# A change to a kernel

A Trainium2 kernel in raw Bass. Each change is traced through the code before it is run; then its result is given, and at the end why.

## The inputs

From the reference program:

~~~python
D_MODEL = 1024
BATCH = 1
SEQ = 256
DEPTH = 1
CHUNK = 64
GLA_HEADS = 4
GLA_DK = 64
GLA_DV = 128
GLA_GATE_RANK = 16
GLA_TAU = 16.0
ATT_HEADS = 8
ATT_DH = 64
IDX_HEADS = 8
IDX_DH = 32
TOPK_MAX = 256
Q_BLOCK = CHUNK
REL_BUCKETS = 32
REL_MAX_DIST = 128
N_GROUPS = 4
EXPERTS_PER_GROUP = 8
N_EXPERTS = N_GROUPS * EXPERTS_PER_GROUP
EXPERT_TOPK = 2
D_EXPERT = 128
EPS = 1e-6
GLA_QK_W = GLA_HEADS * GLA_DK
GLA_V_W = GLA_HEADS * GLA_DV
ATT_W = ATT_HEADS * ATT_DH
IDX_Q_W = IDX_HEADS * IDX_DH
SPLITS = (GLA_QK_W, GLA_QK_W, GLA_V_W, GLA_V_W, GLA_GATE_RANK, ATT_W, ATT_W, ATT_W, IDX_Q_W, IDX_DH, IDX_HEADS, D_MODEL, D_MODEL)
D_IN = 2 * GLA_QK_W + 2 * GLA_V_W + GLA_GATE_RANK + 3 * ATT_W + IDX_Q_W + IDX_DH + IDX_HEADS + 2 * D_MODEL
DEPTH_2 = 2
N_A_LAYERS = DEPTH_2 // 2
N_B_LAYERS = DEPTH_2 - N_A_LAYERS
D_FF = 2816
D_RNN = 1344
N_LRU_BLOCKS = 16
LRU_BLOCK = D_RNN // N_LRU_BLOCKS
CONV_WIDTH = 4
LRU_C = 8.0
N_HEADS = 16
HEAD_DIM = 64
Q_BLOCK_2 = 128
def setup_inputs(seed=0):
    out = dict(first_inputs(seed))
    for name, value in second_inputs(seed + 1).items():
        if name != "x":
            out[name + "_2"] = value
    return out
def setup_inputs(seed=0):
    import zlib
    import numpy as np
    out = dict(_drawn_inputs(seed))
    spreads = {}
    factors = {'g_gla': 4.161,
     'g_q': 8.0,
     'g_k': 8.0,
     'b_re': 8.0,
     'rg_b_a_2': 21.656,
     'rg_b_x_2': 8.0,
     'rel_bias': 3.267,
     'b_rg': 6.391,
     'ffn1_post_g_2': 2.727,
     'ffn2_post_g_2': 3.395,
     'kv_norm_g_2': 2.914}
    for name, (base, spread) in spreads.items():
        noise = np.random.default_rng([zlib.crc32(name.encode()), seed]).standard_normal(out[name].shape)
        drawn = base * np.exp(spread * noise) if base else spread * noise
        out[name] = jnp.asarray(drawn.astype(out[name].dtype))
    for name, factor in factors.items():
        out[name] = (out[name] * factor).astype(out[name].dtype)
    return out
~~~

## The kernel

This version passes the check below. Parts that the changes do not touch are left out, as marked.

~~~python
from contextlib import ExitStack
import numpy as np
import concourse.bass as bass
from concourse import mybir
F32 = mybir.dt.float32
F32R = mybir.dt.float32r
I32 = mybir.dt.int32
ALU = mybir.AluOpType
ACT = mybir.ActivationFunctionType
AX_X = mybir.AxisListType.X
P = 128
D = 1024
T = 256
NT = T // P
KT = D // P
CH = 64
EPS = 1e-6
RING = 6
# ... lines 19 to 27 left out
RNN = 1344
NB, BW = 16, 84
RB, RN, RG = 112, 3, 4
BAND = ((0, 168), (0, 336), (112, 336))
BAND_AT = (0, 168, 448)
# ... lines 33 to 38 left out
for _name, _w in (("ident", 128), ("eps", 1), ("tri", 128), ("half", 2), ("adm", 384), ("causal", 256),
# ... lines 40 to 44 left out
def shape_constants():
    c = np.zeros((P, CN), np.float32)
    def put(name, a):
        lo, hi = CONST[name]
# ... lines 49 to 53 left out
    put("half", (p // CH == np.arange(2)[None, :]).astype(np.float32))
# ... lines 55 to 61 left out
    for at in (0, 32, 64, 96):
        pick[at:at + 16] = np.eye(16)
# ... lines 64 to 84 left out
class Plan:
    def __init__(self):
        self.fills, self.real, self.start = [0] * RING, [], {}
    def phase(self, name, real):
        self.start[name] = len(self.real)
        for r in real:
            i = len(self.real)
            self.fills[i % RING] += r
            self.real.append(self.fills[i % RING] if r else 0)
# ... lines 94 to 121 left out
def two_blocks(nc, A, consts, out):
    with ExitStack() as ctx:
# ... lines 124 to 127 left out
        def over(name, cols, dt, home, at, parts=P):
            return nc.alloc_sbuf_tensor_at(name, [parts] + list(cols), dt, offset=base[home] + 4 * at)
        def sem(name):
            return ctx.enter_context(nc.semaphore(name))
        ps = ctx.enter_context(nc.psum_tensor("ps", [P, 8, 512], F32))
        raw = sb("raw", [RING, PIECE])
        w_hi = sb("w_hi", [RING, PIECE], F32R)
        w_lo = sb("w_lo", [RING, PIECE], F32R)
        x_res = sb("x_res", [NT, D])
        diag = sb("diag", [NT, P])
        rb = sb("rb", [T])
        xT_both = sb("xT_both", [2, KT, T], F32R)
        xT_hi, xT_lo = xT_both[:, 0], xT_both[:, 1]
        hid_hi = sb("hid_hi", [2, T], F32R)
        hid_lo = sb("hid_lo", [2, T], F32R)
        hid_sil = sb("hid_sil", [4, T])
        hid, sil = hid_sil[:, 0:2, :], hid_sil[:, 2:4, :]
# ... lines 145 to 154 left out
        raw_in = [sem(f"raw_in{i}") for i in range(RING)]
        hi_done = sem("hi_done")
        lo_done = sem("lo_done")
        used = sem("used")
# ... lines 159 to 171 left out
        kq_evicted = sem("kq_evicted")
# ... lines 173 to 186 left out
        dve_chain = sem("dve_chain")
# ... lines 188 to 197 left out
        def ar(at, n, parts=P):
            return arena[0:parts, at:at + n]
        small_at = [0]
        def sm(n):
            at = small_at[0]
            small_at[0] += n
            assert small_at[0] <= 880
            return at
# ... lines 206 to 229 left out
        def s_(at, n=1, parts=P):
            return small[0:parts, at:at + n]
# ... lines 232 to 272 left out
        recp = hid_sil[:].rearrange("p a t -> p (a t)")[0:RB, 0:RN * 260].rearrange("p (b c) -> p b c", b=RN)
# ... lines 274 to 287 left out
        m_hi = [(m01_hi, m01_hi, xT_hi, xT_hi)[g][0:RB, RN * (g % 2):RN * (g % 2) + RN, :] for g in range(RG)]
        m_lo = [(m01_lo, m01_lo, xT_lo, xT_lo)[g][0:RB, RN * (g % 2):RN * (g % 2) + RN, :] for g in range(RG)]
        RG_PIECES = [(c, k0, kn) for c, (_, cw) in enumerate(RG_CHUNKS) for k0, kn in k_groups(cw)]
        FK = 66
        fk = ar(0, 16 * T, FK).rearrange("p (h t) -> p h t", h=16)
        fq = ar(4096, 16 * T, FK).rearrange("p (h t) -> p h t", h=16)
# ... lines 294 to 299 left out
        XT = {n: (xT_hi, xT_lo) for n in range(9)}
# ... lines 301 to 345 left out
        def _(sp):
            def piece(i, dst, src, w=None, slot_i=None):
                if w is not None:
                    sp.wait_ge(lo_done, w)
                elif i >= RING:
                    sp.wait_ge(lo_done, i - RING + 1)
                s = (i if slot_i is None else slot_i) % RING
                sp.dma_start(dst(s), src).then_inc(raw_in[s], 16)
# ... lines 354 to 365 left out
            def feed_forward(ph, n):
# ... lines 367 to 377 left out
                if ph == "moe":
                    for f in range(4):
                        at = b + (0, 3, 5, 7)[f]
                        piece(at, square, col_piece(ph, wg, f))
                        piece(at + 1, square, col_piece(ph, wu, f))
# ... lines 383 to 387 left out
                with sp.Fori(2 if ph == "moe" else 1, n // 2) as g:
                    w = [sp.snap(g * 6 + (b + j - RING + 1)) for j in range(6)]
# ... lines 390 to 440 left out
        def _(pool):
            n = [0]
            def load(dst, src):
                pool.dma_start(dst, src, allow_slow_non_contiguous=True).then_inc(small_in, 16)
# ... lines 445 to 463 left out
            for at, name in ((S_CONVB, "rg_conv_b_2"), (S_LAM, "rg_lambda_2"), (S_BA, "rg_b_a_2"), (S_BX, "rg_b_x_2")):
                load(s_(at, RT, RB), A[name][0].rearrange("(b p) -> p b", p=RB))
# ... lines 466 to 481 left out
            for j in range(6):
# ... lines 483 to 485 left out
                if j == 3:
                    pool.wait_ge(sig("fc_ok"), 1)
                    pool.dma_start(fk[64:65, :, :], fn).then_inc(sig("fk_rows"), 16)
                    pool.dma_start(fk[65:66, :, :], C("rows", 16)).then_inc(sig("fk_rows"), 16)
                if j == 4:
                    pool.wait_ge(used, PLAN.start["q"])
                    pool.dma_start(fq[64:65, :, :], C("rows", 16)).then_inc(sig("fq_rows"), 16)
                    pool.dma_start(fq[65:66, :, :], fc).then_inc(sig("fq_rows"), 16)
                if j == 0:
# ... lines 495 to 497 left out
                    for name, w in (("rg_w_a_2", rg_wa), ("rg_w_x_2", rg_wx)):
                        v = A[name][0].rearrange("(g b) i o -> b i g o", b=4)
                        for blk in range(4):
                            for i in range(RN):
                                lo_, hi_ = max(blk * BW, i * RB), min((blk + 1) * BW, (i + 1) * RB)
                                if lo_ < hi_:
                                    at = BAND_AT[i] + blk * BW - BAND[i][0]
                                    pool.dma_start(w[lo_ - i * RB:hi_ - i * RB, :, at:at + BW],
# ... lines 506 to 510 left out
        def _(pe):
            def mm3(o, a_hi, a_lo, b_hi, b_lo, start, stop):
                pe.matmul(o, a_hi, b_hi, start=start, stop=False)
                pe.matmul(o, a_hi, b_lo, start=False, stop=False)
                return pe.matmul(o, a_lo, b_hi, start=False, stop=stop)
# ... lines 516 to 547 left out
            def token_major(i, bank, k0, kn, cw, first, last, kslot=None, xT=(xT_hi, xT_lo)):
                s = i % RING
                pe.wait_ge(lo_done, i + 1)
                hi, lo = slot_view(w_hi, s, kn, cw), slot_view(w_lo, s, kn, cw)
                for k in range(kn):
                    ks = (k0 + k) if kslot is None else kslot + k
                    for t in range(NT):
                        c = slice(t * P, (t + 1) * P)
                        m = mm3(bank(t), xT[0][:, ks, c], xT[1][:, ks, c], hi[:, k, :], lo[:, k, :],
# ... lines 557 to 563 left out
            def channel_major(s, o, step, xT=(xT_hi, xT_lo)):
                hi, lo = slot_view(w_hi, s, KT, P), slot_view(w_lo, s, KT, P)
                for k in range(KT):
                    m = mm3(o, hi[:, k, :], lo[:, k, :], xT[0][:, k, :], xT[1][:, k, :], k == 0, k == KT - 1)
                m.then_inc(used, step)
            def channel_major_wide(s, bank, step, both):
                hi, lo = slot_view(w_hi, s, KT, P), slot_view(w_lo, s, KT, P)
                o = ps[:, bank, :].rearrange("p (a t) -> p a t", a=2)
                for k in range(KT):
                    if k == KT - 1:
                        pe.matmul(ps[:, bank, 0:T], lo[:, k, :], both[:, 0, k, :], start=False, stop=False)
                    m = pe.matmul(o, hi[:, k, :], both[:, :, k, :], start=k == 0, stop=k == KT - 1)
                    if k < KT - 1:
                        pe.matmul(ps[:, bank, 0:T], lo[:, k, :], both[:, 0, k, :], start=False, stop=False)
                m.then_inc(used, step)
            def first_pair(n, i, outs, steps):
                views = [(slot_view(w_hi, (i + z) % RING, KT, P), slot_view(w_lo, (i + z) % RING, KT, P)) for z in range(2)]
# ... lines 581 to 587 left out
                for g in range(2):
                    pe.wait_ge(norm_hi, 4 * n + 3 + g)
                    for z, (hi, lo) in enumerate(views):
                        for k in range(4 * g, 4 * g + 4):
                            pe.matmul(outs[z], hi[:, k, :], xT_hi[:, k, :], start=k == 0, stop=False)
                            pe.matmul(outs[z], lo[:, k, :], xT_hi[:, k, :], start=False, stop=False)
                pe.wait_ge(xT_ready, 4 * (n + 1))
                for z, (hi, lo) in enumerate(views):
                    for k in range(KT):
                        m = pe.matmul(outs[z], hi[:, k, :], xT_lo[:, k, :], start=False, stop=k == KT - 1)
                    m.then_inc(used, steps[z])
            def feed_forward(ph, n, begin, between, after_second=None, both=xT_both, norm_n=None):
                b = PLAN.start[ph]
                c0 = HID0[ph]
                def up(f, i, par, between=None):
                    s = (b + 3 * par) % RING
                    pe.wait_ge(lo_done, i + 1)
                    channel_major_wide(s, 4 + par, 1, both)
# ... lines 606 to 608 left out
                    channel_major_wide((s + 1) % RING, 6 + par, 1, both)
                def up_narrow(i, par, step):
                    s = (b + 3 * par) % RING
                    xT = (both[:, 0], both[:, 1])
                    pe.wait_ge(lo_done, i + 1)
                    channel_major(s, ps[:, 4 + par, 0:T], 1, xT)
                    pe.wait_ge(lo_done, i + 2)
                    channel_major((s + 1) % RING, ps[:, 6 + par, 0:T], step, xT)
                def down(hc, i, par, first, last, s=None, tiles=range(NT)):
                    if s is None:
                        s = (b + 3 * (1 - par) + 2) % RING
                    pe.wait_ge(hid_ready, hc)
                    pe.wait_ge(lo_done, i + 1)
                    for t in tiles:
                        c = slice(t * P, (t + 1) * P)
                        for h in range(2):
                            r = slice(h * WID, (h + 1) * WID)
                            m = mm3(ps[:, 2 * t + h, :], hid_hi[:, par, c], hid_lo[:, par, c],
                                    w_hi[:, s, r], w_lo[:, s, r], first, last)
                    m.then_inc(used if 1 in tiles else sig("half_down") if not last else y0_done, 1)
                if ph == "moe":
                    begin()
                    for f in range(3):
                        down(c0 + f + 1, b + 9 + f, f % 2, f == 0, False, s=(b + 9 + f) % RING)
# ... lines 633 to 649 left out
                s = (b + 3 * n) % RING
# ... lines 651 to 679 left out
            for t in range(NT):
                pe.wait_ge(xT_ready, 2 * t + 2)
                for i, (k0, kn) in enumerate(A_KS):
                    pe.wait_ge(lo_done, i + 1)
                    hi, lo = slot_view(w_hi, i, kn, A_W), slot_view(w_lo, i, kn, A_W)
                    for k in range(kn):
                        c = (slice(None), k0 + k, slice(t * P, (t + 1) * P))
                        m = mm3(ps[:, t, 0:A_W], xT_hi[c], xT_lo[c], hi[:, k, :], lo[:, k, :], k0 + k == 0, k0 + k == KT - 1)
# ... lines 688 to 729 left out
            for a2 in range(2):
                for t in range(NT):
                    at = 4 * a2 + 2 * t
                    m = pe.matmul(ps[:, 7, at:at + 2], la[:, t, a2 * P:(a2 + 1) * P], C("half"), start=True, stop=True)
# ... lines 734 to 810 left out
            def branch(j):
# ... lines 812 to 815 left out
                token_major(PLAN.start["branch"] + j, lambda t: ps[:, bank + t, :], k0, 2, WID, k0 == 0, k0 == 2,
                            kslot=4 * z + k0, xT=((og_hi, og_lo), (xT_hi, xT_lo))[z])
# ... lines 818 to 848 left out
            def out_half(k, t):
                i = PLAN.start["out"] + k
                s = i % RING
                c = slice(t * P, (t + 1) * P)
                pe.wait_ge(lo_done, i + 1)
                for h in range(2):
                    r = slice(h * WID, (h + 1) * WID)
                    m = mm3(ps[:, 2 * t + h, :], xT_hi[:, k, c], xT_lo[:, k, c], w_hi[:, s, r], w_lo[:, s, r],
# ... lines 857 to 882 left out
            def moe_begin():
                b = PLAN.start["moe"]
                views = [(slot_view(w_hi, (b + z) % RING, KT, P), slot_view(w_lo, (b + z) % RING, KT, P)) for z in range(2)]
# ... lines 886 to 892 left out
                def rounded(g):
                    for z, (hi, lo) in enumerate(views):
                        for k in range(4 * g, 4 * g + 4):
                            pe.matmul(ps[:, z, 0:T], hi[:, k, :], xT_hi[:, k, :], start=k == 0, stop=False)
                            pe.matmul(ps[:, z, 0:T], lo[:, k, :], xT_hi[:, k, :], start=False, stop=False)
                for g in range(2):
                    pe.wait_ge(norm_hi, 4 + 3 + g)
                    for k in range(4 * g, 4 * g + 4):
                        routed(k, xT_hi, wr_hi, k == 0, False)
                        routed(k, xT_hi, wr_lo, False, False)
# ... lines 903 to 905 left out
                for k in range(KT):
                    m = routed(k, xT_lo, wr_hi, False, k == KT - 1)
# ... lines 908 to 910 left out
                for z, (hi, lo) in enumerate(views):
                    for k in range(KT):
                        m = pe.matmul(ps[:, z, 0:T], hi[:, k, :], xT_lo[:, k, :], start=False, stop=k == KT - 1)
                    m.then_inc(used, (1, PLAN.step(b + 1))[z])
                def one_up(i, bank):
                    pe.wait_ge(lo_done, i + 1)
                    channel_major(i % RING, ps[:, bank, 0:T], 1)
# ... lines 918 to 948 left out
            def rec_transposes(g):
# ... lines 950 to 952 left out
                for j in range(RN):
                    at = RNN + (RN * g + j) * RB
                    for t in range(NT):
                        m = pe.transpose(ps[0:RB, 4 + j // 2, (j % 2) * T + t * P:(j % 2) * T + (t + 1) * P],
                                         gx[:, t, at:at + RB], ident)
                m.then_inc(sig("rec_ps"), 1)
            def gate_transposes(g):
# ... lines 960 to 964 left out
                for j in range(RN):
                    at = (RN * g + j) * RB
                    for t in range(NT):
                        m = pe.transpose(ps[0:RB, 6 + j // 2, (j % 2) * T + t * P:(j % 2) * T + (t + 1) * P],
                                         gx[:, t, at:at + RB], ident)
                m.then_inc(sig("gateT_ps"), 1)
            def rg_gates(g):
# ... lines 972 to 974 left out
                for z, w, ready in ((0, rg_wa, "r_ps"), (1, rg_wx, "i_ps")):
# ... lines 976 to 979 left out
                    for j in range(RN):
                        terms = ((0, 1), (1, 0, 2), (2, 1))[j]
                        for i in terms:
                            c1 = min(BAND[i][1], (j + 1) * RB)
                            at = BAND_AT[i] + j * RB - BAND[i][0]
                            m = pe.matmul(ps[0:c1 - j * RB, 4 + 2 * z + j // 2, (j % 2) * T:(j % 2 + 1) * T],
                                          w[:, g, at:at + c1 - j * RB], cv[:, i, :], start=i == j, stop=i == terms[-1])
                    m.then_inc(sig(ready), 1)
            def rg_out(g, tiles=range(RN), tokens=range(NT), last=False):
                pe.wait_ge(sig("rgm_ok"), g + 1)
                for j in tiles:
                    b = RN * g + j
                    i = PLAN.start["rgout"] + b
                    s = i % RING
                    pe.wait_ge(lo_done, i + 1)
                    for t in tokens:
                        c = slice(t * P, (t + 1) * P)
                        for h in range(2):
                            r = slice(h * WID, (h + 1) * WID)
                            m = mm3(ps[:, 2 * t + h, :], m_hi[g][:, j, c], m_lo[g][:, j, c],
                                    w_hi[0:RB, s, r], w_lo[0:RB, s, r], b == 0, b == RT - 1)
                    if 1 in tokens:
                        m.then_inc(used, 1)
                if last:
                    m.then_inc(y0_done, 1)
            def rg_in(first, last):
                for q in range(first, last + 1):
                    c, k0, kn = RG_PIECES[q]
                    cw = RG_CHUNKS[c][1]
                    if c >= 2 and k0 == 0:
                        pe.wait_ge(evicted, EV_RG + c - 1)
                    token_major(PLAN.start["rgin"] + q, lambda t: ps[:, 2 * (c % 2) + t, 0:cw], k0, kn, cw,
                                k0 == 0, k0 + kn == KT)
            views = [(slot_view(w_hi, (PLAN.start["rgin"] + q) % RING, 2, WID),
                      slot_view(w_lo, (PLAN.start["rgin"] + q) % RING, 2, WID)) for q in range(4)]
            def rounded(t, g):
                pe.wait_ge(norm_hi, 4 * 3 + 2 * t + g + 1)
                for q in (2 * g, 2 * g + 1):
                    pe.wait_ge(lo_done, PLAN.start["rgin"] + q + 1)
                    for k in range(2):
                        for w in views[q]:
                            pe.matmul(ps[:, t, :], xT_hi[:, 2 * q + k, t * P:(t + 1) * P], w[:, k, :],
                                      start=q == 0 and k == 0 and w is views[q][0], stop=False)
            norm_tile(3, 0)
            keep_warm(WARM[3][1], 7)
            rounded(0, 0)
            for g in range(2):
                norm_group(3, 1, g)
            rounded(1, 0)
            rounded(0, 1)
            rounded(1, 1)
            for t in range(NT):
                pe.wait_ge(xT_ready, 4 * 3 + 2 * t + 2)
                for q in range(4):
                    for k in range(2):
                        m = pe.matmul(ps[:, t, :], xT_lo[:, 2 * q + k, t * P:(t + 1) * P], views[q][0][:, k, :],
                                      start=False, stop=q == 3 and k == 1)
                    if t:
                        m.then_inc(used, 1)
            rg_in(4, 4)
            rec_transposes(0)
            rg_in(5, 8)
            rg_gates(0)
            rg_in(9, 9)
            rec_transposes(1)
            rg_in(10, 13)
            rg_gates(1)
            rg_in(14, 17)
            gate_transposes(0)
            rec_transposes(2)
            rg_in(18, 19)
            rg_gates(2)
            rg_in(20, 20)
            gate_transposes(1)
            rec_transposes(3)
            rg_in(21, 21)
            pe.wait_ge(evicted, EV_RG + 5)
            rg_out(0, tokens=(0,))
            pe.wait_ge(evicted, EV_RG + 6)
            rg_out(0, tokens=(1,))
            rg_gates(3)
            rg_out(1, (0,))
            gate_transposes(2)
            rg_out(1, (1, 2))
            gate_transposes(3)
            rg_out(2)
            rg_out(3, tokens=(0,), last=True)
            rg_out(3, tokens=(1,))
            feed_forward("ffn1", FT, None, lambda: spread(4, 3), norm_n=4)
            b = PLAN.start["kv"]
            first_pair(5, b, (ps[:, 0, 0:T], ps[:, 1, 0:T]), (1, 1))
            spread(5, 7)
            for j in range(2, 8):
# ... lines 1073 to 1079 stand in the diff
                m = mm3(ps[0:16, 4, 0:T], wf_hi[:, k, :], wf_lo[:, k, :], xT_hi[:, k, :], xT_lo[:, k, :],
                        k == 0, k == KT - 1)
            m.then_inc(sig("f_ps"), 1)
            pe.wait_ge(norm_rb, RB_AT[5])
            i = chunk(b + 8, lambda t: ps[:, t, :], WID)
            pe.wait_ge(sig("fz_ok"), 1)
            norm(6)
            chunk(i, lambda t: ps[:, 2 + t, :], WID)
            def values_evicted():
                pe.wait_ge(evicted, EV_RG + 6 + 2)
            pe.wait_ge(xT_ready, 28)
            feed_forward("ffn2", FT, None, None, values_evicted, x6_both)
            def q_half(j, half):
                i = PLAN.start["q"] + j
                s = i % RING
                if half == 0:
                    pe.wait_ge(lo_done, i + 1)
# ... lines 1097 to 1105 stand in the diff
                bk = 6 + h % 2
                pe.wait_ge(kq_evicted, 8 + h // 2 + 1)
                if h >= 2:
                    pe.wait_ge(sig("logit_read"), 8 + h - 1)
                for o, q, n in ((ps[:, bk, 0:P], slice(0, P), P), (ps[:, bk, P:P + T], slice(P, T), T)):
                    m = pe.matmul(o, fq[:, h, q], fk[:, h, 0:n], start=True, stop=True)
                m.then_inc(sig("logit_ps"), 1)
            def fp_transposes(h):
                pe.wait_ge(sig("prob_ok"), 16 + 2 * h + 2)
                if h:
                    pe.wait_ge(sig("pT_ok"), 8 + h)
                if h % 4 == 2 and h > 4:
                    pe.wait_ge(sig("oaT_ok"), 2 + h // 4)
                for j in range(3):
                    m = pe.transpose(ps[:, 5, j * P:(j + 1) * P], fP[:, h % 4, j * P:(j + 1) * P], ident)
                m.then_inc(sig("pT_ps"), 1)
            def fpv(h):
                pe.wait_ge(sig("pT_ok"), 8 + h + 1)
                if h % 4 == 0 and h:
                    pe.wait_ge(sig("oa_ok"), 2 + h // 4)
                v = slice(64 * h, 64 * h + 64)
                o0 = slice(64 * (h % 4), 64 * (h % 4) + 64)
                o1 = slice(256 + 64 * (h % 4), 256 + 64 * (h % 4) + 64)
                pe.matmul(ps[:, 4, o0], fPT[:, h % 4, 0:P], fv[:, 0, v], start=True, stop=True)
                pe.matmul(ps[:, 4, o1], fPT[:, h % 4, P:2 * P], fv[:, 0, v], start=True, stop=False)
                pe.matmul(ps[:, 4, o1], fPT[:, h % 4, 2 * P:3 * P], fv[:, 1, v], start=False, stop=True)\
                    .then_inc(sig("att_ps"), 1)
            def fo_transposes(b, h):
                pe.wait_ge(sig("oa_ok"), 2 + b + 1)
                pe.wait_ge(sig("pT_ok"), 8 + h)
                for k in range(2):
                    for t in range(NT):
                        m = pe.transpose(ps[:, 5, (2 * k + t) * P:(2 * k + t + 1) * P],
                                         fo[:, t, (2 * b + k) * P:(2 * b + k + 1) * P], ident)
                m.then_inc(sig("oaT_ps"), 1)
            def o_half(k, t):
                i = PLAN.start["o"] + k
                s = i % RING
                if t == 0:
                    pe.wait_ge(lo_done, i + 1)
                    pe.wait_ge(sig("oaT_ok"), 2 + k // 2 + 1)
                    if k == 0:
                        pe.wait_ge(kq_evicted, 16)
                c = slice(t * P, (t + 1) * P)
                for h in range(2):
                    r = slice(h * WID, (h + 1) * WID)
                    m = mm3(ps[:, 2 * t + h, :], oT_hi[:, k, c], oT_lo[:, k, c], w_hi[:, s, r], w_lo[:, s, r],
                            k == 0, k == KT - 1)
                if t:
                    m.then_inc(used, 1)
                elif k == KT - 1:
                    m.then_inc(y0_done, 1)
            first_pair(7, PLAN.start["q"], (ps[:, 0, 0:T], ps[:, 1, 0:T]), (1, 1))
            spread(7, 5)
            for half in range(2):
                q_half(2, half)
            q_half(3, 0)
            pe.wait_ge(sig("fk_rows"), 32)
            pe.wait_ge(sig("fq_rows"), 32)
            pe.wait_ge(norm_rb, RB_AT[7])
            fqk(0)
            fqk(1)
            for h in range(16):
                if h + 2 < 16:
                    fqk(h + 2)
                if h % 4 == 2 and h > 4:
                    fo_transposes(h // 4 - 1, h)
                if h == 0:
                    q_half(3, 1)
                elif h <= 8:
                    q_half(4 + (h - 1) // 2, (h - 1) % 2)
                else:
                    o_half((h - 9) // 2, (h - 9) % 2)
                fp_transposes(h)
                if h:
# ... lines 1181 to 1191 left out
        def _(act):
            ch = [0]
            def link(ins):
                ch[0] += 1
                ins.then_inc(act_chain, 1)
                act.wait_ge(act_chain, ch[0])
            def hi(i, cols=PIECE, parts=P):
                if i >= len(PLAN.real) or not PLAN.real[i]:
                    return
                act.wait_ge(raw_in[i % RING], 16 * PLAN.real[i])
                if i >= RING:
                    act.wait_ge(used, i - RING + 1)
                act.activation(w_hi[0:parts, i % RING, 0:cols], raw[0:parts, i % RING, 0:cols], ACT.Copy)\
# ... lines 1205 to 1244 left out
            def spread(n, bank):
                act.wait_ge(sig("rb_ps"), RB_AT[n])
                act.activation(rb[:], ps[:, bank, 0:T], ACT.Copy).then_inc(norm_rb, 1)
# ... lines 1248 to 1256 left out
            def feed_forward(ph, n):
# ... lines 1258 to 1264 left out
                with act.Fori(4 if ph == "moe" else 2, n - 2, 2) as f:
                    i0 = act.snap(f * 3 + b)
                    h8 = act.snap(f * 8)
                    for par in range(2):
                        for j in range(3):
                            off = 3 * par + 3 + j
                            s = (b + off) % RING
                            fill = 16 * PLAN.real[b + 6 + off]
                            hi_at(s, h8 + (fill - 16), i0 + (off - RING + 1))
# ... lines 1274 to 1283 left out
            def y_squares(j, w, half):
                sqrt_table()
                for t in range(NT):
                    if t == 0:
                        act.wait_ge(y0_done, half)
# ... lines 1289 to 1400 left out
            def softmax(h, logit, mins, sums, pbuf, sg, at=0):
                for t in range(NT):
                    c = slice(0, P) if t == 0 else slice(P, 3 * P)
                    act.wait_ge(sig(sg), 2 * (at + h) + t + 1)
# ... lines 1405 to 1407 left out
            def pt_copy(h, src_sg, dst, nbuf, sg, pv_sg, bank, at=0):
                act.wait_ge(sig(src_sg), at + h + 1)
                if h >= nbuf:
                    act.wait_ge(sig(pv_sg), at + h - nbuf + 1)
                act.activation(dst[:, h % nbuf, :], ps[:, bank, 0:384], ACT.Copy).then_inc(sig(sg), 1)
            def oa_split(z):
                act.wait_ge(sig("oaT_ps"), z + 1)
                act.activation(xT_hi[:, 4 + 2 * z:6 + 2 * z, :].rearrange("p k t -> p (k t)"), ps[:, 5, :], ACT.Copy)\
# ... lines 1416 to 1428 left out
            def mix_split(h):
                act.wait_ge(sig("mixT_ps"), h + 1)
                for t in range(NT):
                    act.activation(xT_hi[:, 4 * h:4 * h + 4, t * P:(t + 1) * P],
# ... lines 1433 to 1631 left out
        def _(dve):
            ch = [0]
            def link(ins):
                ch[0] += 1
                ins.then_inc(dve_chain, 1)
                dve.wait_ge(dve_chain, ch[0])
            def lo(i, cols=PIECE, parts=P):
# ... lines 1639 to 1641 left out
                s = i % RING
# ... lines 1643 to 1648 left out
            def head_rsqrt(dst, src, n, scale):
                m, t1, t2 = s_(S_TMP, n), s_(S_TMP + 32, n), s_(S_TMP + 64, n)
                link(dve.tensor_scalar(m, src, scale, EPS, ALU.mult, ALU.add))
                link(dve.tensor_scalar(t1.bitcast(I32), m.bitcast(I32), 1, None, ALU.logical_shift_right))
                link(dve.tensor_scalar(t2.bitcast(I32), t1.bitcast(I32), -1.0, 1597463007.0, ALU.mult, ALU.add))
                for j in range(3):
                    link(dve.tensor_tensor(t1, t2, t2, ALU.mult))
                    link(dve.scalar_tensor_tensor(t1, t1, -0.5, m, ALU.mult, ALU.mult))
                    if j < 2:
                        link(dve.scalar_tensor_tensor(t2, t1, 1.5, t2, ALU.add, ALU.mult))
                link(dve.scalar_tensor_tensor(dst, t1, 1.5, t2, ALU.add, ALU.mult))
            def row_rsqrt(dst, ssq, root, ssq_sem, root_sem, out_sem, count, post=1.0):
                m, y, t1 = s_(S_TMP), s_(S_TMP + 32), s_(S_TMP + 64)
                dve.wait_ge(ssq_sem, count)
                link(dve.tensor_scalar(m, ssq, 1.0 / D, EPS, ALU.mult, ALU.add))
# ... lines 1664 to 1667 left out
                dve.scalar_tensor_tensor(dst, t1, 1.5 * post, y, ALU.add, ALU.mult).then_inc(out_sem, 1)
# ... lines 1669 to 1694 left out
            def scale_gate(w_used, par, bank, both=None):
                if both is None:
                    dve.wait_ge(used, w_used)
                    dve.tensor_tensor(sil[:, par, :], ps[:, bank, 0:T], rb[:], ALU.mult).then_inc(gate_scaled, 1)
                    return
                dve.wait_ge(used, w_used)
                dve.tensor_reduce(sil[:, par, :], ps[:, bank, :].rearrange("p (a t) -> p t a", a=2), AX_X, ALU.add)\
                    .then_inc(gate_sum, 1)
                dve.wait_ge(gate_sum, both)
                dve.tensor_tensor(sil[:, par, :], sil[:, par, :], rb[:], ALU.mult).then_inc(gate_scaled, 1)
            def unweighted(f, w_used, bank):
                dve.wait_ge(silu_done, f + 1)
                dve.tensor_tensor(sil[:, f, :], sil[:, f, :], rb[:], ALU.mult).then_inc(hid_scl, 1)
# ... lines 1708 to 1718 left out
            def hidden(w_silu, w_used, par, e, cnt, cmb, bank, beside=None, both=None, free=None):
                dve.wait_ge(silu_done, w_silu)
                dve.tensor_tensor(sil[:, par, :], sil[:, par, :], rb[:], ALU.mult).then_inc(hid_scl, 1)
# ... lines 1722 to 1731 left out
                else:
                    dve.wait_ge(used, w_used)
                    dve.tensor_reduce(hid[:, par, :], ps[:, bank, :].rearrange("p (a t) -> p t a", a=2), AX_X, ALU.add)\
# ... lines 1735 to 1744 left out
            def feed_forward(ph, n, norm_n, beside=None, low=False):
# ... lines 1746 to 1787 left out
                with dve.Fori(4 if moe else 2, n - 2, 2) as f:
                    i0 = dve.snap(f * 3 + b)
                    for par in range(2):
                        for j in range(3):
                            off = 3 * par + 3 + j
                            lo_at((b + off) % RING, i0 + (off + 1))
# ... lines 1794 to 1801 left out
            def residual(w, first):
                for t in range(NT):
# ... lines 1804 to 1809 left out
                    for g in range(2):
                        r = slice(4 * g, 4 * g + 4)
                        dve.tensor_tensor(xv[:, :, :, r], yv[:, :, :, r], xv[:, :, :, r], ALU.add)\
                            .then_inc(x_ready if g else x_part, 1)
            def post_norm(j, w, y0, half):
                dve.wait_ge(post_in, 16 * (j + 1))
                post = 0.5 if half else 1.0
                m, y, t1 = s_(S_TMP), s_(S_TMP + 32), s_(S_TMP + 64)
                for t in range(NT):
# ... lines 1819 to 1828 left out
                    link(dve.tensor_scalar(m, s_(S_YSQ + 2 * t + 1), 1.0 / D, EPS, ALU.mult, ALU.add))
                    link(dve.scalar_tensor_tensor(m, s_(S_YSQ + 2 * t), 1.0 / D, m, ALU.mult, ALU.add))
# ... lines 1831 to 1834 left out
                    dve.scalar_tensor_tensor(s_(S_YR + t), t1, 1.5 * post, y, ALU.add, ALU.mult).then_inc(y_rstd, 1)
                    dve.wait_ge(y_rstd, 2 * j + t + 1)
                    dve.wait_ge(y_gained, 4 * j + 2 * t + 2)
                    if j == 5:
                        for h in range(2):
                            r = slice(h * WID, (h + 1) * WID)
                            dve.scalar_tensor_tensor(x_res[:, t, r], xn[:, t, r], s_(S_YR + t), x_res[:, t, r], ALU.mult,
                                                     ALU.add).then_inc(x_ready, 1)
                    elif t == 0:
                        dve.scalar_tensor_tensor(x_res[:, t, :], xn[:, t, :], s_(S_YR + t), x_res[:, t, :], ALU.mult, ALU.add)\
                            .then_inc(x_ready, 1)
                    else:
                        xv = x_res[:, t, :].rearrange("p (c k) -> p c k", k=KT)
                        zv = xn[:, t, :].rearrange("p (c k) -> p c k", k=KT)
                        for g in range(2):
                            r = slice(4 * g, 4 * g + 4)
                            dve.scalar_tensor_tensor(xv[:, :, r], zv[:, :, r], s_(S_YR + t), xv[:, :, r], ALU.mult, ALU.add)\
# ... lines 1852 to 1873 left out
            def scores(t, n):
# ... lines 1875 to 1877 left out
                for h in range(8):
# ... lines 1879 to 1882 left out
                    else:
                        link(dve.scalar_tensor_tensor(sc, r, w, sc, ALU.mult, ALU.add))
# ... lines 1885 to 1887 left out
                link(dve.tensor_tensor(sc, sc, adm, ALU.add))
# ... lines 1889 to 1922 left out
            for c in range(4):
                for a2 in range(2):
                    for hh in range(2):
# ... lines 1926 to 1930 left out
                        else:
                            m = dve.scalar_tensor_tensor(o, state[r, a2, c - 1, :],
                                                         small[r, S_DEC + 4 * a2 + c:S_DEC + 4 * a2 + c + 1],
                                                         u, ALU.mult, ALU.add)
# ... lines 1935 to 1950 left out
            dve.tensor_reduce(s_(S_SS, 8), sq[:, 0, :].rearrange("p (h e) -> p h e", e=P), AX_X, ALU.add)\
# ... lines 1952 to 1968 left out
            link(dve.tensor_reduce(s_(S_SS, 32), sq[:].rearrange("p t (h d) -> p (t h) d", d=64), AX_X, ALU.add))
# ... lines 1970 to 1987 left out
            def logits(h):
# ... lines 1989 to 1991 left out
                for t in range(NT):
                    c = slice(0, P) if t == 0 else slice(P, 3 * P)
                    j0 = P if t == 0 else 0
                    m = dve.tensor_tensor(prob[:, h % 4, c], ps[:, 6 + h % 2, c], bias[:, h, j0:T], ALU.add)
# ... lines 1996 to 1999 left out
                for t in range(NT):
                    c = slice(0, P) if t == 0 else slice(P, 3 * P)
                    dve.tensor_tensor_reduce(prob[:, h % 4, c], prob[:, h % 4, c], notsel[:, t, 0:(t + 1) * P], -1.0, 3.0e38,
                                             ALU.add, ALU.min, s_(S_MIN + 2 * h + t)).then_inc(sig("nl_ok"), 1)
# ... lines 2004 to 2012 left out
            def oa_remainder(z):
                dve.wait_ge(sig("oaT_hi"), z + 1)
                r = slice(4 + 2 * z, 6 + 2 * z)
                dve.tensor_tensor(xT_lo[:, r, :].rearrange("p k t -> p (k t)"), ps[:, 5, :],
                                  xT_hi[:, r, :].rearrange("p k t -> p (k t)").bitcast(F32), ALU.subtract).then_inc(sig("oaT_ok"), 1)
# ... lines 2018 to 2039 left out
            def mix(h):
# ... lines 2041 to 2045 left out
                dve.tensor_tensor(xn[:, :, r], xn[:, :, r], sq[:, :, r], ALU.add).then_inc(sig("mixed_ok"), 1)
            def mix_remainder(h):
                dve.wait_ge(sig("mixT_hi"), 2 * h + 2)
                for t in range(NT):
                    o = (slice(None), slice(4 * h, 4 * h + 4), slice(t * P, (t + 1) * P))
                    m = dve.tensor_tensor(xT_lo[o], ps[:, 6 - 2 * h + t, :].rearrange("p (k c) -> p k c", k=4),
                                          xT_hi[o].bitcast(F32), ALU.subtract)
# ... lines 2053 to 2067 left out
            for t in range(NT):
                m = dve.scalar_tensor_tensor(lg[:, t, :], ps[:, 3, 64 * t:64 * t + 36], s_(S_RSTD + t), s_(S_BR, 36),
                                             ALU.mult, ALU.add)
# ... lines 2071 to 2073 left out
            def v2(i, n, at=0):
                return rt[i][:, 0:16].rearrange("p (t c) -> p t c", t=NT)[:, :, at:at + n]
# ... lines 2076 to 2079 left out
            def first_of(dst, vals, best, prio, n, tmp, tb):
                link(dve.tensor_tensor(tmp, vals, bc(best, n), ALU.is_equal))
                link(dve.tensor_tensor(tmp, tmp, prio, ALU.mult))
                link(dve.tensor_reduce(tb, tmp, AX_X, ALU.max))
                link(dve.tensor_tensor(dst, tmp, bc(tb, n), ALU.is_equal))
            gmax, tb = rt[3][:, 0:2], rt[3][:, 8:10]
            link(dve.tensor_reduce(gmax, gl, AX_X, ALU.max))
# ... lines 2087 to 2093 left out
            for t in range(NT):
                m = dve.tensor_reduce(eg[:, t], em[:, t].rearrange("p g e -> p e g"), AX_X, ALU.add)
            link(m)
            v1, vv2 = rt[8][:, 0:2], rt[8][:, 8:10]
            link(dve.tensor_reduce(v1, eg, AX_X, ALU.max))
            o1, o2 = v2(9, 8), v2(12, 8)
            first_of(o1, eg, v1, prio8, 8, v2(13, 8), tb)
            link(dve.scalar_tensor_tensor(v2(14, 8), o1, NEG, eg, ALU.mult, ALU.add))
            link(dve.tensor_reduce(vv2, v2(14, 8), AX_X, ALU.max))
# ... lines 2103 to 2108 left out
            link(dve.tensor_scalar(w1, d, 1.0, None, ALU.add))
# ... lines 2110 to 2114 left out
            link(dve.tensor_tensor(o1, o1, o2, ALU.add))
# ... lines 2116 to 2124 left out
            def softplus():
                y, s1, s2, acc = (s_(S_SP, RT, RB), s_(S_TMP, RT, RB), s_(S_TMP + 32, RT, RB), s_(S_TMP + 64, RT, RB))
                dve.wait_ge(sig("lam_exp"), 1)
                link(dve.tensor_scalar(s2, y, 2.0, None, ALU.add))
# ... lines 2129 to 2131 left out
                link(dve.tensor_scalar(acc, s2, 2.0 / 17, 2.0 / 15, ALU.mult, ALU.add))
                for k in range(13, 0, -2):
                    link(dve.tensor_tensor(acc, acc, s2, ALU.mult))
                    link(dve.tensor_scalar(acc, acc, 2.0 / k, None, ALU.add))
                link(dve.tensor_tensor(acc, acc, s1, ALU.mult))
                link(dve.tensor_scalar(s1, s_(S_LAM, RT, RB), -1.0, 0.0, ALU.mult, ALU.max))
                link(dve.tensor_tensor(acc, acc, s1, ALU.add))
# ... lines 2139 to 2152 left out
            def conv(g):
# ... lines 2154 to 2156 left out
                for j in range(RN):
                    bl = RN * g + j
                    dve.wait_ge(dve_chain, ch[0] - RN + 1)
                    chained(dve.tensor_scalar(cv[:, j, :], recp[:, j, 0:T], s_(S_CONVW + bl, 1, RB),
                                              s_(S_CONVB + bl, 1, RB), ALU.mult, ALU.add))
                for k in range(1, 4):
                    done = ch[0] - RN
                    for j in range(RN):
                        bl = RN * g + j
                        dve.wait_ge(dve_chain, done + j + 1)
                        m = dve.scalar_tensor_tensor(cv[:, j, :], recp[:, j, k:k + T], s_(S_CONVW + RT * k + bl, 1, RB),
                                                     cv[:, j, :], ALU.mult, ALU.add)
                        if k < 3:
                            chained(m)
                m.then_inc(sig("conv_ok"), 1)
            def input_gate(g):
                dve.wait_ge(sig("conv_ok"), g + 1)
                dve.wait_ge(sig("i_done"), RN * (g + 1))
                link(dve.tensor_tensor(gi[g % 2], gi[g % 2], cv, ALU.mult))
            def one_minus(g):
                dve.wait_ge(sig("exps_ok"), g + 1)
                dve.scalar_tensor_tensor(tv, qv, 1.0, tv, ALU.add, ALU.mult).then_inc(sig("om_ok"), 1)
            def scan(g):
                dve.wait_ge(sig("sqrt_ok"), g + 1)
                link(dve.tensor_tensor(gi[g % 2], gi[g % 2], tv, ALU.mult))
                for j in range(RN):
                    dve.tensor_tensor_scan(hv[g % 2][:, j, :], av[:, j, :], gi[g % 2][:, j, :], 0.0, ALU.mult, ALU.add)\
                        .then_inc(sig("scan_ok"), 1)
            def gated(g):
                dve.wait_ge(sig("scan_ok"), RN * (g + 1))
                dve.wait_ge(sig("gateT_ps"), g + 1)
                for j in range(RN):
                    m = dve.tensor_tensor(hv[g % 2][:, j, :], ps[0:RB, 6 + j // 2, (j % 2) * T:(j % 2 + 1) * T],
                                          hv[g % 2][:, j, :], ALU.mult)
                m.then_inc(sig("mul_ok"), 1)
            def hidden_lo(g):
                dve.wait_ge(sig("rgm_hi"), g + 1)
                dve.tensor_tensor(m_lo[g], hv[g % 2], m_hi[g].bitcast(F32), ALU.subtract).then_inc(sig("rgm_ok"), 1)
            link(dve.memset(recp[:, :, 0:3], 0.0))
            rg_los(4, 8)
            conv(0)
            rg_los(9, 14)
            input_gate(0)
            conv(1)
            one_minus(0)
            rg_los(15, 16)
            scan(0)
            rg_los(17, 19)
            input_gate(1)
            gated(0)
            conv(2)
            one_minus(1)
            rg_los(20, 21)
            scan(1)
            rg_los(22, 22)
            hidden_lo(0)
            rg_los(23, 25)
            input_gate(2)
            gated(1)
            conv(3)
            one_minus(2)
            rg_los(26, 27)
            hidden_lo(1)
            scan(2)
            rg_los(28, 30)
            input_gate(3)
            gated(2)
            one_minus(3)
            hidden_lo(2)
            rg_los(31, 31)
            scan(3)
            gated(3)
            rg_los(32, 33)
            hidden_lo(3)
            lo(PLAN.start["ffn1"])
            lo(PLAN.start["ffn1"] + 1)
            post_norm(1, PLAN.start["ffn1"], 3, False)
            norm(4, ahead=(PLAN.start["ffn1"] + 3,))
            feed_forward("ffn1", FT, 4, low=True)
            post_norm(2, PLAN.start["kv"], 4, True)
            norm(5, ahead=(PLAN.start["kv"] + 2, PLAN.start["kv"] + 3))
            b = PLAN.start["kv"]
# ... lines 2239 to 2250 stand in the diff
            dve.tensor_scalar(fz, fz, s_(S_BF, 1, 16), None, ALU.add).then_inc(sig("fz_ok"), 1)
            for j in range(12, 16):
                lo(b + j)
            norm(6)
            lo(PLAN.start["ffn2"])
            lo(PLAN.start["ffn2"] + 1)
            def forget_operands():
                dve.wait_ge(sig("fl_ok"), 1)
                dve.wait_ge(sig("fz_ok"), 1)
                link(dve.tensor_scalar(fz, fz, 0.0, None, ALU.min))
                link(dve.tensor_tensor(fz, fz, fe, ALU.subtract))
                link(dve.tensor_tensor_scan(fc, C("rows", 16), fz, 0.0, ALU.mult, ALU.add))
                dve.tensor_scalar(fn, fc, -1.0, None, ALU.mult).then_inc(sig("fc_ok"), 1)
            forget_operands()
            feed_forward("ffn2", FT, 5)
            post_norm(3, PLAN.start["q"], 5, True)
            norm(7, ahead=(PLAN.start["q"] + 2, PLAN.start["q"] + 3))
# ... lines 2268 to 2276 stand in the diff
                dve.wait_ge(sig("logit_ps"), 8 + h + 1)
                if h >= 4:
                    dve.wait_ge(sig("pT_ps"), 8 + h - 3)
                for t in range(NT):
                    c = slice(0, P) if t == 0 else slice(P, 3 * P)
                    j0 = P if t == 0 else 0
                    dve.tensor_tensor_reduce(fP[:, h % 4, c], ps[:, 6 + h % 2, c], C("causal")[:, j0:T], -1.0, 3.0e38,
                                             ALU.add, ALU.min, s_(S_MIN + 2 * h + t)).then_inc(sig("nl_ok"), 1)
                dve.wait_ge(sig("nl_ok"), 16 + 2 * h + 2)
                dve.sem_inc(sig("logit_read"), 1)
            def fo_remainder(z):
                dve.wait_ge(sig("oaT_hi"), 2 + z + 1)
                dve.tensor_tensor(oT_lo[:, 2 * z:2 * z + 2, :].rearrange("p k t -> p (k t)"), ps[:, 5, :],
                                  oT_hi[:, 2 * z:2 * z + 2, :].rearrange("p k t -> p (k t)").bitcast(F32),
                                  ALU.subtract).then_inc(sig("oaT_ok"), 1)
            dve.wait_ge(norm_rb, RB_AT[7])
            q_evict(0)
            lo(b + 4)
            q_evict(1)
            mask(0)
            mask(1)
            lo(b + 5)
            q_evict(2)
            lo(b + 6)
            for h in range(16):
                if h + 2 < 16:
                    mask(h + 2)
                if h % 4 == 0 and h:
                    att_out(dve, link, h // 4 - 1)
                if h % 4 == 2 and h > 4:
                    fo_remainder(h // 4 - 1)
                if h in (0, 2, 4, 6, 8):
                    q_evict(3 + h // 2)
                if h == 0:
                    lo(b + 7)
                elif h > 1 and h % 2 == 0:
                    lo(PLAN.start["o"] + h // 2 - 1)
            lo(PLAN.start["o"] + 7)
            att_out(dve, link, 3)
            fo_remainder(3)
            lo(PLAN.start["ffn3"])
            lo(PLAN.start["ffn3"] + 1)
            post_norm(4, PLAN.start["ffn3"], 6, False)
            norm(8, ahead=(PLAN.start["ffn3"] + 3,))
            feed_forward("ffn3", FT, 8, low=True)
            post_norm(5, len(PLAN.real), 7, True)
_INS = ['x', 'g_mix', 'w_in', 'w_alpha2', 'b_alpha', 'g_gla', 'w_br_gla', 'g_q', 'g_k', 'rel_bias', 'w_br_att', 'w_out',
        'g_ffn', 'w_rg', 'b_rg', 'w_re', 'b_re', 'w_gate', 'w_up', 'w_down', 'ffn1_pre_g_2', 'ffn1_w_gate_2',
        'ffn1_w_up_2', 'ffn1_w_down_2', 'ffn1_post_g_2', 'mix_pre_g_2', 'mix_post_g_2', 'ffn2_pre_g_2',
        'ffn2_w_gate_2', 'ffn2_w_up_2', 'ffn2_w_down_2', 'ffn2_post_g_2', 'rg_w_in_2', 'rg_conv_w_2',
        'rg_conv_b_2', 'rg_w_a_2', 'rg_b_a_2', 'rg_w_x_2', 'rg_b_x_2', 'rg_lambda_2', 'rg_w_out_2', 'kv_norm_g_2',
        'w_kv_2', 'w_fgate_2', 'b_fgate_2', 'attn_w_q_2', 'attn_w_o_2']
_OUT = (1, 256, 1024)
def kernel(**inputs):
    import numpy as _np
    import concourse.bacc as _bacc
    from concourse import mybir as _mybir
    from concourse.bass_utils import run_bass_kernel_spmd as _run
    nc = _bacc.Bacc("TRN2", target_bir_lowering=False, num_devices=1)
    arrays, args = {}, {}
    for name in _INS:
        a = _np.ascontiguousarray(inputs[name])
        arrays[f"in_{name}_dram"] = a
        args[name] = nc.dram_tensor(f"in_{name}_dram", a.shape, _mybir.dt.from_np(a.dtype), kind="ExternalInput").ap()
    c = shape_constants()
    arrays["shape_constants_dram"] = c
    consts = nc.dram_tensor("shape_constants_dram", c.shape, _mybir.dt.float32, kind="ExternalInput").ap()
    out = nc.dram_tensor("out_0_dram", _OUT, _mybir.dt.float32, kind="ExternalOutput").ap()
    two_blocks(nc, args, consts, out)
    r = _run(nc, [arrays], core_ids=[0])
    return r.results[0]["out_0_dram"]
~~~

## The check

Each version is built for the chip and then run in the instruction-level simulator with its race detector on. The run must end, and the outputs must be finite and agree with the reference within bounds. A version can fail by a data race, a semaphore race, a deadlock, NaN or inf, wrong values, a read of memory that it has not written, or a refusal by the build. The simulator fills memory that was never written with NaN and refuses most reads of bytes that still belong to an earlier tile.

## Change 1, to the kernel above

~~~diff
--- before.py
+++ after.py
@@ -1073,7 +1073,7 @@
                 pe.wait_ge(lo_done, b + j + 1)
                 if j >= 4:
                     pe.wait_ge(kq_evicted, j - 3)
-                channel_major((b + j) % RING, ps[:, j % 4, 0:T], 1)
+                channel_major_wide((b + j) % RING, j % 4, 1, xT_both)
             pe.wait_ge(kq_evicted, 8)
             pe.wait_ge(sig("wf_ok"), 1)
             for k in range(KT):
@@ -1097,9 +1097,13 @@
                     if j >= 4:
                         pe.wait_ge(kq_evicted, 8 + j - 3)
                 hi, lo = slot_view(w_hi, s, KT, P), slot_view(w_lo, s, KT, P)
+                o = ps[:, j % 4, :].rearrange("p (a t) -> p a t", a=2)
+                for k in range(4 * half, 4 * half + 4 - half):
+                    pe.matmul(o, hi[:, k, :], xT_both[:, :, k, :], start=k == 0, stop=False)
                 for k in range(4 * half, 4 * half + 4):
-                    m = mm3(ps[:, j % 4, 0:T], hi[:, k, :], lo[:, k, :], xT_hi[:, k, :], xT_lo[:, k, :],
-                            k == 0, k == KT - 1)
+                    m = pe.matmul(ps[:, j % 4, 0:T], lo[:, k, :], xT_both[:, 0, k, :], start=False, stop=False)
+                if half:
+                    m = pe.matmul(o, hi[:, KT - 1, :], xT_both[:, :, KT - 1, :], start=False, stop=True)
                 if half:
                     m.then_inc(used, 1)
             def fqk(h):
@@ -2239,12 +2243,19 @@
             dve.wait_ge(sig("wf_hi"), 1)
             dve.tensor_tensor(wf_lo[:], w_f, wf_hi[:].bitcast(F32), ALU.subtract).then_inc(sig("wf_ok"), 1)
             dve.wait_ge(norm_rb, RB_AT[5])
+            kq_sum = hid_sil[:, 0, :]
+            def halves_sum(j):
+                if j < 2:
+                    return ps[:, j, 0:T]
+                link(dve.tensor_reduce(kq_sum, ps[:, j % 4, :].rearrange("p (a t) -> p t a", a=2), AX_X, ALU.add))
+                return kq_sum
             for j in range(8):
                 lo(b + 4 + j)
                 dve.wait_ge(used, b + j + 1)
+                src = halves_sum(j)
                 for e in range(2):
                     r = slice(64 * e, 64 * e + 64)
-                    m = dve.tensor_tensor(fk[0:64, 2 * j + e, :], ps[r, j % 4, 0:T], rb[r, :], ALU.mult)
+                    m = dve.tensor_tensor(fk[0:64, 2 * j + e, :], src[r, :], rb[r, :], ALU.mult)
                 m.then_inc(kq_evicted, 1)
             dve.wait_ge(sig("f_ps"), 1)
             link(dve.tensor_tensor(fz, ps[0:16, 4, 0:T], rb[0:16, :], ALU.mult))
@@ -2268,9 +2279,10 @@
             b = PLAN.start["q"]
             def q_evict(j):
                 dve.wait_ge(used, b + j + 1)
+                src = halves_sum(j)
                 for e in range(2):
                     r = slice(64 * e, 64 * e + 64)
-                    m = dve.scalar_tensor_tensor(fq[0:64, 2 * j + e, :], ps[r, j % 4, 0:T], 0.125, rb[r, :],
+                    m = dve.scalar_tensor_tensor(fq[0:64, 2 * j + e, :], src[r, :], 0.125, rb[r, :],
                                                  ALU.mult, ALU.mult)
                 m.then_inc(kq_evicted, 1)
             def mask(h):
~~~

### Trace

**Step 1. The hunks.**
- Hunk 1 (PE, key projection, j = 2..7): `channel_major` becomes `channel_major_wide` on bank `j % 4`. The output grows from columns 0:256 to the whole bank. `used` still gets 1 per j.
- Hunk 2 (PE, `q_half`): `mm3` is replaced by wide matmuls into `o` (bank `j % 4` as [2, 256]) and narrow `lo` matmuls into columns 0:256. The last wide one carries `stop` and `used`.
- Hunk 3 (DVE, key eviction): new `kq_sum = hid_sil[:, 0, :]` and `halves_sum(j)`, a linked `tensor_reduce` from PSUM for j ≥ 2. The multiplies read `src[r, :]` beside `rb[r, :]`. `dve_chain` gains increments.
- Hunk 4 (DVE, `q_evict`): the same `halves_sum` and `src`.

**Step 2. Arithmetic and flags on PE.** Does the bank hold the right sum?
- `o` is 2 × 256 = 512 fp32, one 2 KiB bank, the limit per matmul.
- Hunk 1: k = 0 starts with the wide matmul (`start=k == 0`), which writes all 512 columns. Half 0 gathers hi·xhi + lo·xhi and half 1 gathers hi·xlo. These are the three terms of `mm3`.
- Hunk 2, half 0: wide k = 0..3 with start at 0, then narrow k = 0..3.
- Hunk 2, half 1: `range(4, 7)` gives wide k = 4, 5, 6, then narrow k = 4..7, then wide k = 7 with `stop=True`. Every k appears once wide and once narrow.
- Between the halves run `fqk` (banks 6, 7), transposes (bank 5) and `fpv` (bank 4). The Trainium skill, "PSUM — Partial Sum Buffer", states that a first matmul clears bits only in its own bank, so banks 0..3 keep theirs.
- j = 0, 1 come from `first_pair` in columns 0:T, and `halves_sum` returns `ps[:, j, 0:T]` for them. The sums agree.

**Step 3. `xT_both` reads.** `xT_hi, xT_lo = xT_both[:, 0], xT_both[:, 1]`: these are the same bytes as before. `first_pair` has already passed `pe.wait_ge(xT_ready, 4 * (n + 1))` before either loop, which covers both halves.

**Step 4. Newly written columns 256:512.** Is an earlier reader still in those banks?
- Keys: j = 2, 3 take banks 2, 3. These held the ffn1 output, read whole by `post_norm(2)`, whose result feeds `norm(5)` and so `xT_ready`.
- j = 4 waits `kq_evicted >= 1` (bank 0), j = 6 waits `>= 3` (bank 2), j = 7 waits `>= 4` (bank 3).
- For j ≥ 2 the only PSUM read is the reduce. It is finished by `link` before the multiplies issue, and `kq_evicted` rides on the second multiply.
- Queries: j = 4 waits `8 + 1`, j = 7 waits `8 + 4`, and `o_half` waits 16. The banks stay guarded.

**Step 5. Semaphore counts.** `used` and `kq_evicted` keep their counts. `link` adds 6 + 6 to `ch[0]` and waits on the running value, so increments and waits stay in step. No new wait crosses engines, so no cycle forms.

**Step 6. Operands of the multiplies.** For j ≥ 2 both inputs now lie in SBUF. For e = 0 both start at partition 0. For e = 1 `kq_sum[64:128]` and `rb[64:128]` both start at 64. The Trainium skill, "VectorE: DVE Perf Modes", says the build refuses two SBUF inputs whose start partitions differ; here they are equal. The output `fk[0:64]` with an SBUF input at 64 already occurred through `rb[r, :]`. The reduce has one PSUM input and an fp32 SBUF output of shape [128, 256]. No tensor is added, so space is unchanged.

**Step 7. First write of `kq_sum`.** It aliases `hid[:, 0, :]` and `recp`. The key loop follows ffn1 and `post_norm(2)`, and the query loop follows ffn2 and `post_norm(3)`. PE's `down` reads `hid_hi` and `hid_lo`, not `hid`. The earlier readers of `hid` feed those split tensors, hence the down matmuls and `used`, which DVE has waited on. Whether another `over` or arena name shares these bytes is decided in lines left out. Each read of `kq_sum` follows its own reduce through `link`, so nothing unwritten is read.

**Step 8. Rewrite of `kq_sum` in the key loop.** One buffer serves j = 2..7. Is the write of trip j + 1 ordered after the reads of trip j?
- j = 2: `lo(b + 6)`, wait `used >= b + 3`, reduce, link, multiply e = 0 (no increment), multiply e = 1 (`kq_evicted` → 3).
- j = 3: `lo(b + 7)`, wait `used >= b + 4`, then the reduce overwrites `kq_sum`.
- DVE never waits on `kq_evicted`. The link of trip 3 waits after its reduce, not before it.
- `used >= b + 4` comes from PE's j = 3, which has no `kq_evicted` wait since j < 4.
- `lo(b + 7)` depends on ACT's `hi(b + 7)`, which waits `used >= b + 7 - 6 + 1 = b + 2`, that is PE's j = 1. That says nothing about DVE's trip 2. The body of `lo` is left out.
- j = 5 overwrites what trip 4 read (`kq_evicted` → 5). PE's j = 5 waited only for 2.
- j = 7 overwrites what trip 6 read (→ 7). PE's j = 7 waited only for 4.
- So no printed semaphore joins the reads of trip j to the write of trip j + 1. Only the DVE queue lies between them.

**Step 9. Does queue order suffice?** The Trainium skill, "VectorE: DVE Perf Modes", describes the per-op drain as a gap between starts and warns that it is no visibility fence. Its measurements concern read-after-write; on write-after-read within DVE the Trainium skill does not say. The printed code gives a sign of how such reuse is treated: `conv` waits `dve.wait_ge(dve_chain, ch[0] - RN + 1)` before rewriting `cv`, just after `input_gate` linked its read of `cv`. `forget_operands` waits on DVE's own `fz_ok`, and `mask` waits on its own `nl_ok`. The new reuse has no such wait. One `lo` subtract sits between read and write, but its increment `lo_done` is not waited on by DVE in any printed line.

**Step 10. The query loop.** `q_evict(2)` reads `kq_sum` (→ 11). Then come `lo(b + 6)`, `mask(2)` and `q_evict(3)`. `mask` ends in `dve.wait_ge(sig("nl_ok"), 16 + 2 * h + 2)` on later DVE instructions, which gives a completion point between the two uses, provided DVE completes in order. Trips 4..7 also have `mask` calls between them, so this loop is the safer one.

**Step 11. Weighing.** Values, banks, counts and operand rules hold. The one open place is step 8: the reduce of trip 3 writes `hid_sil[:, 0, :]` while no printed wait follows the two multiplies of trip 2 that read it. The missing edge is the same on every schedule. A pass remains possible if write-after-read in one DVE queue counts as ordered, or if `lo` holds a self-wait. The forecast is a data race on `kq_sum` in the key eviction loop, first at j = 3.

Verdict before the run: it fails with a data race (chance of passing: 40 in 100).

### Result

The version failed with a data race.

~~~text
RaceCondition: Single-core race (core 0)
WRITE(hid_sil) without proper synchronization with prior op READ(hid_sil) which is DVE instruction #1449, but this WRITE is only synchronized with DVE instructions through #1448.
Prior Instruction I-8820 : DVE TensorTensor wait:S[dve_chain]>=301 out=[dt.float32@arena_set+1024:[[17040, 64], [1, 256]]] in=[dt.float32@hid_sil_set:[[1024, 64], [1, 256]], dt.float32@rb_set:[[256, 64], [1, 256]]] op=AluOpType.mult 
Current Instruction I-8825 : DVE TensorReduce wait:S[used]>=328 out=[dt.float32@hid_sil_set:[[1024, 128], [1, 256]]] in=[dt.float32@ps_set+1536:[[4096, 128], [1, 256], [256, 2]]] op=AluOpType.add axis=AxisListType.X  update:S[dve_chain]++1
~~~

## Trying a fix

Step 8 found this. I-8820 is trip 2's first multiply (DVE #1449), I-8825 trip 3's reduce on bank 3, covered only through #1448. The repair needs a DVE wait on the previous trip's `kq_evicted` before each reduce; in `halves_sum` it covers both loops.

~~~diff
--- before.py
+++ after.py
@@ -2245,7 +2245,8 @@
             dve.wait_ge(norm_rb, RB_AT[5])
             kq_sum = hid_sil[:, 0, :]
-            def halves_sum(j):
+            def halves_sum(j, evicted_before):
                 if j < 2:
                     return ps[:, j, 0:T]
+                dve.wait_ge(kq_evicted, evicted_before)
                 link(dve.tensor_reduce(kq_sum, ps[:, j % 4, :].rearrange("p (a t) -> p t a", a=2), AX_X, ALU.add))
                 return kq_sum
@@ -2253,5 +2254,5 @@
                 lo(b + 4 + j)
                 dve.wait_ge(used, b + j + 1)
-                src = halves_sum(j)
+                src = halves_sum(j, j)
                 for e in range(2):
                     r = slice(64 * e, 64 * e + 64)
@@ -2280,5 +2281,5 @@
             def q_evict(j):
                 dve.wait_ge(used, b + j + 1)
-                src = halves_sum(j)
+                src = halves_sum(j, 8 + j)
                 for e in range(2):
                     r = slice(64 * e, 64 * e + 64)
~~~

Before trip j's reduce, trips 0 to j - 1 have raised `kq_evicted` to j, or to 8 + j for queries, through their second multiplies. Waiting for that count covers both reads of `kq_sum`. Every counted increment precedes the wait in the DVE queue, so no deadlock arises, and later ones follow it. No count or space changes. What remains is a hidden alias or another reuse of `hid_sil` in left-out lines, a modest risk. Chance of passing: 87 in 100.

The patched version passed the check.

The run confirms that waiting for the previous trip's `kq_evicted` closes the reported race and that no second fault follows; the patched version was not run on a chip. This cures the fault and keeps the wide matmuls. At j = 2 the wait is not needed for `kq_sum`, since trips 0 and 1 read PSUM. The wait in `q_evict` was not tested alone.

## Why change 1 failed

The rule comes from the message: a DVE write must be ordered by a wait or an explicit drain after an earlier DVE read of the same bytes, and queue order does not count. Before the change the multiplies read PSUM directly, whose reuse PE guarded with `pe.wait_ge(kq_evicted, j - 3)`.

Harm on a chip is unsettled: neither version was run on one.

The trace in hindsight. Step 8 decided it and holds, with the right buffer, engine and trip.

The failing run settles both doubts of step 11: the checker does not count DVE queue order for a write after a read, and `lo(b + 7)` supplies no wait that covers the read. Step 10 stays open. The query loop without the added wait is not run alone, because the patched version guards both loops.

Left-out lines carried step 4 (what `post_norm(2)` reads from banks 2 and 3), step 7 (earlier readers of `hid`, aliases) and step 9 (the `lo` body). The patched version passes without touching those places.

To carry over. When a change in raw Bass routes several loop trips through one SBUF scratch buffer on DVE, look for a semaphore wait before the next trip's write that covers the previous trip's last read. Here the wait on `used` stood between them and did not cover it. A `link` on the write makes the DVE instructions after it wait for that write; it does not make the write wait for earlier reads.
